# A change to a kernel

A Trainium2 kernel in Tile for eight cores. Each change is traced through the code before it is run; then its result is given, and at the end why.

## The inputs

From the reference program:

~~~python
D_MODEL = 2048
BATCH = 1
SEQ = 512
DEPTH = 1
HG_HEADS = 8
HG_DK = 128
HG_DV = 128
HG_FDIM = HG_HEADS * HG_DK
HG_WIDTH = HG_HEADS * HG_DV
HG_CHUNK = 64
NSA_HEADS = 16
NSA_KV = 4
NSA_HG = NSA_HEADS // NSA_KV
HEAD_DIM = 128
NSA_WIDTH = NSA_HEADS * HEAD_DIM
NSA_KVW = NSA_KV * HEAD_DIM
CMP_LEN = 32
CMP_STRIDE = 16
CMP_HIDDEN = 512
SEL_LEN = 64
SEL_TOPK = 16
WINDOW = 512
Q_BLOCK = 128
ROPE_THETA = 500000.0
ROT_DIM = HEAD_DIM // 4
EPS = 1e-6
IN_SPLITS = (HG_FDIM, HG_FDIM, HG_WIDTH, HG_WIDTH,
             NSA_WIDTH,
             NSA_KVW, NSA_KVW, NSA_KVW, NSA_KVW, NSA_KVW, NSA_KVW,
             3 * NSA_HEADS, NSA_WIDTH,
             2 * D_MODEL)
IN_COLS = sum(IN_SPLITS)
kernel_name = "hgrn2_nsa_gated_hybrid"
_first_inputs = setup_float32
_narrow_inputs = setup_float32
~~~

The reference program's inputs, by name, type and shape, before any split over the cores:

~~~text
x: bfloat16 [1, 512, 2048]
norm_w: bfloat16 [1, 2048]
w_in: bfloat16 [1, 2048, 15408]
hg_lb_logits: bfloat16 [2, 1024]
hg_norm_w: bfloat16 [1, 128]
cmp_k_pos: bfloat16 [1, 32, 128]
cmp_k_w1: bfloat16 [1, 4096, 512]
cmp_k_b1: bfloat16 [1, 512]
cmp_k_w2: bfloat16 [1, 512, 128]
cmp_v_pos: bfloat16 [1, 32, 128]
cmp_v_w1: bfloat16 [1, 4096, 512]
cmp_v_b1: bfloat16 [1, 512]
cmp_v_w2: bfloat16 [1, 512, 128]
w_branch_hg: bfloat16 [1, 1024, 2048]
w_branch_nsa: bfloat16 [1, 2048, 2048]
w_out: bfloat16 [1, 2048, 2048]
final_norm_w: bfloat16 [2048]
~~~

## The kernel

This version passes the check below.

~~~python
import numpy as np
from concourse import bass, mybir
BF = mybir.dt.bfloat16
F32 = mybir.dt.float32
ACT = mybir.ActivationFunctionType
ALU = mybir.AluOpType
AX = mybir.AxisListType
ALL8 = ("core_a", "core_b", "hbm")
HG_Q, HG_F, HG_I, HG_Z = 0, 1024, 2048, 3072
NQ, KCMP, KSLC, GATE, NZ, MG = 4096, 6144, 7168, 9216, 9264, 11312
NEG = -1e30
def input_shard_spec():
    return {
        "cmp_k_w1": (None, "hbm", ("core_a", "core_b")),
        "cmp_v_w1": (None, "hbm", ("core_a", "core_b")),
        "w_branch_hg": (None, None, ALL8),
        "w_branch_nsa": (None, None, ALL8),
        "w_out": (None, None, ALL8),
        "final_norm_w": (ALL8,),
    }
def _bf16(a):
    import ml_dtypes
    return np.ascontiguousarray(a, dtype=np.float32).astype(ml_dtypes.bfloat16)
def _bc(ap, dim, n):
    shape = list(ap.shape)
    assert shape[dim] == 1, shape
    shape[dim] = n
    return ap.broadcast_to(shape)
def _consts():
    p = np.arange(128)
    ident = np.eye(128)
    neg = np.where(p[None, :] > p[:, None], NEG, 0.0)
    masks = []
    for h in (1, 2, 4, 8, 16, 32, 64):
        u = np.arange(64)
        t = (u // h) * 2 * h + h + u % h
        masks.append(((p[:, None] // (2 * h)) == (t[None, :] // (2 * h))) & ((p[:, None] // h) % 2 == 0))
    masks = np.concatenate(masks, 1).astype(np.float64)
    cm = np.zeros((128, 4, 32))
    for qt in range(4):
        tt = qt * 128 + p[:, None]
        n = np.arange(32)[None, :]
        cm[:, qt] = (n < 31) & (n * 16 + 31 <= tt)
    cmneg = np.where(cm > 0, 0.0, NEG)
    early = ident
    late = np.concatenate([neg, masks, cmneg.reshape(128, 128), cm.max(2)], 1)
    inv = 500000.0 ** (-np.arange(0, 32, 2) / 32.0)
    ang = np.float32(np.arange(512))[None, :] * np.float32(inv)[:, None]
    c, sn = np.cos(ang), np.sin(ang)
    C, S = np.concatenate([c, c], 0), np.concatenate([-sn, sn], 0)
    keys, plain = np.stack([C, S], 1), np.stack([np.ones_like(C), np.zeros_like(S)], 1)
    rope = np.stack([keys, plain, keys * 128 ** -0.5]).astype(np.float32)
    nat = np.stack([keys, plain]).transpose(0, 3, 2, 1).reshape(2, 4, 128, 2, 32).transpose(0, 2, 3, 1, 4).astype(np.float32)
    return _bf16(early), _bf16(late), rope, np.ascontiguousarray(nat)
def kernel(tc, ins, outs):
    nc = tc.nc
    out = outs[0]
    w_in = ins["w_in"][0].rearrange("(k p) c -> p k c", p=128)
    early_np, late_np, rope_np, nat_np = _consts()
    early_d = nc.inline_tensor(early_np, name="c_early")
    late_d = nc.inline_tensor(late_np, name="c_late")
    rope_d = nc.inline_tensor(rope_np, name="c_rope")
    nat_d = nc.inline_tensor(nat_np, name="c_nat")
    SCALE = 128 ** -0.5
    from contextlib import ExitStack
    with ExitStack() as es:
        cp = es.enter_context(tc.sbuf_pool(name="cp", bufs=1))
        wk = es.enter_context(tc.sbuf_pool(name="wk", bufs=2))
        pm = es.enter_context(tc.psum_pool(name="pm", bufs=3))
        pq = es.enter_context(tc.psum_pool(name="pq", bufs=2))
        pt = es.enter_context(tc.psum_pool(name="pt", bufs=2))
        po = es.enter_context(tc.psum_pool(name="po", bufs=1))
        def T(shape, dt, name, tag=None, bufs=None):
            return cp.tile(shape, dt, name=name, tag=tag or name, bufs=bufs)
        def W(shape, dt, name, tag, bufs):
            return wk.tile(shape, dt, name=name, tag=tag, bufs=bufs)
        def fA(shape, name):
            return W(shape, F32, name, "fA", 3)
        xnT = [T([128, 4, 512], BF, f"xnT{c}", f"rx{c}") for c in range(4)]
        rsr = T([1, 2, 8, 64], BF, "rsr")
        cmpb = T([128, 10, 512], BF, "cmpb", "rc0")
        kvr = T([128, 8, 512], BF, "kvr", "rkva")
        kvs = T([128, 8, 512], BF, "kvs", "rkvb")
        hidr = T([128, 8, 2, 32], F32, "hidr")
        oga = T([128, 8, 512], BF, "oga")
        DEP = mybir.DependencyInfo(mybir.DependencyClass.Sync, mybir.DependencyReason.DATA)
        NOSYNC = mybir.DependencyInfo(mybir.DependencyClass.NoSync, mybir.DependencyReason.DATA)
        loads = []
        gate = []
        def after(inst, on):
            tc.add_manual_dep(inst.ins, on.ins.name, DEP, reason="load order")
        def D(out, in_):
            i = nc.sync.dma_start(out=out, in_=in_)
            if len(loads) >= 3:
                after(i, loads[-3])
            for g in gate:
                after(i, g)
            gate.clear()
            loads.append(i)
            return i
        D0 = nc.sync.dma_start
        D1 = nc.scalar.dma_start
        early = T([128, 128], BF, "early")
        nw16 = T([16, 128], BF, "nw16")
        ident = early[:, 0:128]
        xs = [T([128, 2048], BF, "xs0", "xs"), T([128, 2048], BF, "xs1", "xsn")]
        xs += [W([128, 2048], BF, f"xs{i}", "ot", 2) for i in (2, 3)]
        def xload(c):
            D0(out=xs[c][:].rearrange("p (t d) -> p t d", t=4),
               in_=ins["x"][0].rearrange("(t p) d -> p t d", p=128)[:, :, c * 512:(c + 1) * 512])
        xload(0)
        D0(out=early[:], in_=early_d[:, :])
        D1(out=nw16[:], in_=ins["norm_w"].rearrange("o (k p) -> (o k) p", p=128))
        pid_a = nc.scalar.partition_id()
        pid = nc.sync.partition_id()
        x64 = T([128, 1024], BF, "x64", "og2")
        D1(out=x64[:], in_=ins["x"][0, bass.ds(pid_a * 64, 64), :].rearrange("t (h d) -> (t h) d", h=2))
        pid_t = nc.tensor.partition_id()
        pid_v = nc.vector.partition_id()
        w_sw = T([128, 16, 256], BF, "w_sw", "wb", 3)
        for c in range(4):
            if c:
                xload(c)
            D0(out=w_sw[:, 4 * c:4 * c + 4, :], in_=w_in[:, 4 * c:4 * c + 4, bass.ds(pid * 256 + KSLC, 256)])
        vec = T([43, 128], BF, "vec")
        half = pid % 2
        def wload(name, pieces, split=2):
            n = sum(b for _, b in pieces)
            t = T([128, 16, n], BF, name, "ws" if n < 200 else "wb", 4 if n < 200 else 3)
            step = 16 // split
            for i in range(split):
                o = 0
                for base, width in pieces:
                    D(out=t[:, i * step:(i + 1) * step, o:o + width],
                      in_=w_in[:, i * step:(i + 1) * step, bass.ds(base, width)])
                    o += width
            return t
        mhalf = T([128, 1], F32, "mhalf")
        nc.gpsimd.memset(mhalf[:], -0.5)
        def rsqrt(dst, src, scale, shape):
            tmp = fA(list(shape), "rs_tmp")
            nc.vector.tensor_scalar(out=tmp[:], in0=src, scalar1=scale, scalar2=1e-6, op0=ALU.mult, op1=ALU.add)
            nc.gpsimd.tensor_tensor(out=dst, in0=tmp[:], in1=mhalf[0:shape[0], :].broadcast_to(list(shape)), op=ALU.pow)
        cst = {}
        def open_cc(bufs, sems):
            if "cm" in cst:
                cst["cm"].__exit__(None, None, None)
            cst["cm"] = tc.collective(replica_groups=[list(range(8))], shared_outs=[t[:] for t in bufs], sems=sems)
            cst["cc"] = cst["cm"].__enter__()
            cst["sems"] = iter(cst["cc"].sems)
        open_cc([rsr, cmpb, kvr, hidr, oga], 5)
        def bcast(dst, src, pat, acq=None, **kw):
            s, cc = next(cst["sems"]), cst["cc"]
            if kw.get("a2a"):
                inc = cc.remote_dma_broadcast_einops(dst, src, remote_sem=s, rearrange=pat)
            else:
                inc = cc.remote_dma_broadcast_einops(dst, src, remote_sem=s, repeat=pat)
            cst["trig"] = next(i for i in reversed(nc.cur_bb.bb.instructions) if "RemoteDMABroadcast" in type(i).__name__)
            cc.wait_inc(s, inc, acquire=[acq if acq is not None else dst])
        epst = T([128, 1], F32, "epst")
        nc.gpsimd.memset(epst[:], 1e-6)
        def rstd_act(dst, src, scale, n):
            nc.scalar.activation(dst, src, ACT.Sqrt, bias=epst[0:n, :], scale=scale)
            nc.vector.reciprocal(out=dst, in_=dst)
        zt = T([128, 512], BF, "zt", "og")
        nc.vector.memset(zt[:], 0.0)
        wps = pm.tile([128, 512], F32, name="mm")
        for _ in range(8):
            nc.tensor.matmul(wps[:], zt[:, 0:128], zt[:], start=True, stop=True)
        wact = T([128, 1], F32, "wact")
        nc.scalar.activation(wact[:], zt[:, 0:1], ACT.Tanh)
        onesb = T([128, 128], BF, "onesb")
        nc.gpsimd.memset(onesb[:], 1.0)
        ones1 = onesb[:, 0:1]
        nwp = pt.tile([128, 16], BF, name="tr")
        nc.tensor.transpose(nwp[:], nw16[:], ident[0:16, 0:16])
        nwT = T([128, 16], F32, "nwT")
        nc.vector.tensor_copy(out=nwT[:], in_=nwp[:])
        e64 = T([128, 64], BF, "e64")
        ev = ident.rearrange("p (t h) -> p t h", h=2)
        nc.vector.tensor_tensor(out=e64[:], in0=ev[:, :, 0], in1=ev[:, :, 1], op=ALU.add)
        swps = [pm.tile([128, 512], F32, name="mm") for _ in range(2)]
        def xtrans(c):
            xv = xs[c][:].rearrange("p (t d) -> p t d", t=4)
            for j in range(4):
                k = c * 4 + j
                tp = (pt, pq)[k % 2].tile([128, 4, 128], BF, name=("tr", "sq")[k % 2])
                for tt in range(4):
                    nc.tensor.transpose(tp[:, tt, :], xv[:, tt, j * 128:(j + 1) * 128], ident)
                tv = tp[:].rearrange("p a b -> p (a b)")
                if k % 2:
                    nc.scalar.activation(xnT[c][:, j, :], tv, ACT.Copy, scale=nwT[:, k:k + 1])
                else:
                    nc.vector.tensor_scalar(out=xnT[c][:, j, :], in0=tv, scalar1=nwT[:, k:k + 1], scalar2=None, op0=ALU.mult)
        swp = [t[:].rearrange("p (t c) -> p t c", t=2) for t in swps]
        swl = [None, None]
        def sw_mm(c):
            for k in range(4 * c, 4 * c + 4):
                for tt in range(4):
                    b = tt // 2
                    m = nc.tensor.matmul(swp[b][:, tt % 2, :], xl(k, tt), w_sw[:, k, :], start=(k == 0 and tt % 2 == 0),
                                         stop=(k == 15 and tt % 2 == 1))
                    if swl[b] is not None:
                        tc.add_manual_dep(m.ins, swl[b].ins.name, NOSYNC, reason="one accumulation group of the bank")
                    swl[b] = m
        def xr(k):
            return xnT[k // 4][:, k % 4, :]
        def xl(k, tt):
            return xnT[k // 4][:, k % 4, tt * 128:(tt + 1) * 128]
        xtrans(0)
        ss = T([128, 1], F32, "ss")
        nc.scalar.activation(x64[:], x64[:], ACT.Square, accum_out=ss[:])
        ssh = T([128, 1], BF, "ssh")
        nc.vector.tensor_copy(out=ssh[:], in_=ss[:])
        ssl = T([128, 1], BF, "ssl")
        nc.vector.tensor_tensor(out=ssl[:], in0=ss[:], in1=ssh[:], op=ALU.subtract)
        xtrans(1)
        sw_mm(0)
        rcol = po.tile([64, 1], F32, name="o")
        nc.tensor.matmul(rcol[:], e64[:], ssh[:], start=True, stop=False)
        nc.tensor.matmul(rcol[:], e64[:], ssl[:], start=False, stop=True)
        rsf = T([64, 1], F32, "rsf")
        rsqrt(rsf[:], rcol[:], 1.0 / 2048, [64, 1])
        xtrans(2)
        sw_mm(1)
        rhl = T([64, 2], BF, "rhl")
        nc.vector.tensor_copy(out=rhl[:, 0:1], in_=rsf[:])
        nc.vector.tensor_tensor(out=rhl[:, 1:2], in0=rsf[:], in1=rhl[:, 0:1], op=ALU.subtract)
        rrow = po.tile([1, 2, 64], F32, name="o")
        for a in range(2):
            nc.tensor.matmul(rrow[:, a, :], rhl[:, a:a + 1], ident[0:64, 0:64], start=True, stop=True)
        rss = T([1, 2, 64], BF, "rss")
        nc.vector.tensor_copy(out=rss[:], in_=rrow[:])
        bcast(rsr[:], rss[:], "R p a t -> S p a R t")
        xtrans(3)
        sw_mm(2)
        sw_mm(3)
        ropes = {}
        def rope_load(i, var):
            t = T([32, 2, 512], F32, f"rope{i}")
            D(out=t[:], in_=rope_d[2] if var is None else rope_d[bass.ds(var, 1), :, :, :].squeeze(0))
            ropes[i] = t
        w_f = wload("w_f", [(pid * 128 + HG_F, 128)])
        rnat = T([128, 2, 4, 32], F32, "rnat")
        D(out=rnat[:], in_=nat_d[bass.ds((pid // 2) % 2, 1), :, :, :, :].squeeze(0))
        D0(out=vec[0:1, :], in_=ins["hg_norm_w"][:, :])
        D0(out=vec[1:3, :], in_=ins["hg_lb_logits"][:, bass.ds(pid * 128, 128)])
        D0(out=vec[3:7, :], in_=ins["cmp_k_b1"][0].rearrange("(a b) -> a b", b=128))
        D0(out=vec[7:11, :], in_=ins["cmp_v_b1"][0].rearrange("(a b) -> a b", b=128))
        D0(out=vec[11:27, :], in_=ins["cmp_k_pos"][0, bass.ds(half * 16, 16), :])
        D0(out=vec[27:43, :], in_=ins["cmp_v_pos"][0, bass.ds(half * 16, 16), :])
        w_hq = wload("w_hq", [(pid * 128 + HG_Q, 128)])
        w_cmp = wload("w_cmp", [(pid * 128 + KCMP, 128)])
        rope_load(0, pid // 4)
        w_nq = wload("w_nq", [(pid * 256 + NQ, 256)])
        rope_load(2, None)
        w_v = wload("w_v", [(pid * 128 + HG_I, 128), (pid * 6 + GATE, 6)])
        late = T([128, 708], BF, "late")
        D(out=late[:], in_=late_d[:, :])
        neg = late[:, 0:128]
        masks = late[:, 128:576]
        cmneg = late[:, 576:704].rearrange("p (q n) -> p q n", q=4)
        seen = late[:, 704:708]
        w_hz = wload("w_hz", [(pid * 128 + HG_Z, 128)])
        w1 = []
        def w1load(nm):
            t = T([128, 16, 128], BF, nm + "s", "ws", 4)
            for i in range(2):
                D(out=t[:, 8 * i:8 * i + 8, :], in_=ins[nm][0].rearrange("(l d) h -> d l h", d=128)[:, 8 * i:8 * i + 8, :])
            w1.append(t)
        w1load("cmp_k_w1")
        w_nz = wload("w_nz", [(pid * 256 + NZ, 256)])
        w1load("cmp_v_w1")
        w2 = []
        for nm in ("cmp_k_w2", "cmp_v_w2"):
            t = T([128, 4, 128], BF, nm + "s")
            D(out=t[:], in_=ins[nm][0].rearrange("(q h) d -> h q d", h=128))
            w2.append(t)
        w_m0 = wload("w_m0", [(pid * 256 + MG, 256)])
        w_m1 = wload("w_m1", [(pid * 256 + MG + 2048, 256)])
        wbh = T([128, 8, 256], BF, "wbh", "ws", 4)
        D(out=wbh[:], in_=ins["w_branch_hg"][0].rearrange("(k p) c -> p k c", p=128))
        wbn = T([128, 16, 256], BF, "wbn", "wb", 3)
        D(out=wbn[:], in_=ins["w_branch_nsa"][0].rearrange("(k p) c -> p k c", p=128))
        wo = T([128, 16, 256], BF, "wo", "wb", 3)
        D(out=wo[:], in_=ins["w_out"][0].rearrange("(k p) c -> p k c", p=128))
        xres = T([128, 4, 256], BF, "xres")
        D(out=xres[:], in_=ins["x"][0].rearrange("(t p) c -> p t c", p=128)[:, :, bass.ds(pid * 256, 256)])
        fnw = T([128, 256], BF, "fnw")
        D(out=fnw[:], in_=_bc(ins["final_norm_w"].rearrange("(o c) -> o c", o=1), 0, 128))
        vps = pt.tile([128, 44], BF, name="tr")
        nc.tensor.transpose(vps[:, 0:43], vec[:], ident[0:43, 0:43])
        vT = T([128, 43], F32, "vT")
        nc.scalar.activation(vT[:], vps[:, 0:43], ACT.Copy)
        hgw = T([128, 1], F32, "hgw")
        nc.gpsimd.tensor_scalar(out=hgw[:], in0=vT[:, 0:1], scalar1=0.5, scalar2=None, op0=ALU.mult)
        lbd = T([128, 1], F32, "lbd")
        nc.gpsimd.tensor_sub(out=lbd[:], in0=vT[:, 1:2], in1=vT[:, 2:3])
        lbt = T([128, 1], F32, "lbt")
        nc.scalar.activation(lbt[:], lbd[:], ACT.Tanh, scale=0.5)
        fa = T([128, 1], F32, "fa")
        fb = T([128, 1], F32, "fb")
        nc.gpsimd.tensor_scalar(out=fa[:], in0=lbt[:], scalar1=0.25, scalar2=0.75, op0=ALU.mult, op1=ALU.add)
        nc.gpsimd.tensor_scalar(out=fb[:], in0=lbt[:], scalar1=-0.25, scalar2=0.25, op0=ALU.mult, op1=ALU.add)
        def projT(w, c0, n=128, name="mm", behind=None, at=11):
            ps = pm.tile([128, 512], F32, name=name)
            for k in range(16):
                i = nc.tensor.matmul(ps[0:n, :], w[:, k, c0:c0 + n], xr(k), start=(k == 0), stop=(k == 15))
                if behind and k == at:
                    tc.add_manual_dep(behind.ins, i.ins.name, NOSYNC, reason="its input is late")
            return ps
        def norm(ps):
            t = fA([128, 512], "nrm")
            nc.vector.tensor_tensor(out=t[:], in0=ps[:], in1=rbc[:], op=ALU.mult)
            return t
        def rope_evac(ps, dst, tC, tS, scale):
            ps = norm(ps)
            nc.scalar.activation(dst, ps[:], ACT.Copy, scale=scale)
            t1 = fA([32, 512], "t1")
            nc.gpsimd.tensor_tensor(out=t1[:], in0=ps[0:32, :], in1=tC, op=ALU.mult)
            t2 = fA([32, 512], "t2")
            nc.vector.stream_shuffle(out=t2[:], in_=ps[0:32, :], mask=[(m + 16) % 32 for m in range(32)])
            nc.vector.tensor_tensor(out=t2[:], in0=t2[:], in1=tS, op=ALU.mult)
            nc.vector.tensor_tensor(out=dst[0:32], in0=t1[:], in1=t2[:], op=ALU.add)
        rps = pq.tile([128, 512], F32, name="sq")
        rps3 = rps[:].rearrange("p (r t) -> p r t", r=8)
        for a in range(2):
            rmm = nc.tensor.matmul(rps3, onesb[0:1, :], rsr[:, a], start=(a == 0), stop=(a == 1))
        rbc = T([128, 512], F32, "rbc")
        nc.scalar.activation(rbc[:], rps[:], ACT.Copy)
        rst = T([128, 4], F32, "rst")
        rtp = po.tile([128, 4], F32, name="o")
        for tt in range(4):
            for a in range(2):
                nc.tensor.matmul(rtp[:, tt:tt + 1], rsr[:, a, 2 * tt:2 * tt + 2, :], onesb[0:1, 0:1], start=(a == 0), stop=(a == 1))
        nc.vector.tensor_copy(out=rst[:], in_=rtp[:])
        rsth = T([128, 4], F32, "rsth")
        nc.vector.tensor_scalar(out=rsth[:], in0=rst[:], scalar1=0.5, scalar2=None, op0=ALU.mult)
        z32 = T([128, 4, 2, 32], F32, "z32")
        knv = kvs[:, 0:4:2, :].rearrange("p u (t c) -> p t u c", t=4)
        for tt in range(4):
            v = swp[tt // 2][:, tt % 2, :].rearrange("p (u c) -> p u c", u=2)
            nc.scalar.activation(z32[:, tt], v[:, :, 0:32], ACT.Copy, scale=rst[:, tt:tt + 1])
            nc.scalar.activation(knv[:, tt], v, ACT.Copy, scale=rst[:, tt:tt + 1])
        zr = T([128, 4, 2, 32], F32, "zr")
        zt2 = T([128, 4, 2, 32], F32, "zt2")
        for a in range(2):
            sl, so = slice(16 * a, 16 * a + 16), slice(16 - 16 * a, 32 - 16 * a)
            nc.vector.tensor_tensor(out=zt2[:, :, :, sl], in0=z32[:, :, :, so], in1=_bc(rnat[:, 1, :, sl].unsqueeze(2), 2, 2), op=ALU.mult)
        nc.gpsimd.tensor_tensor(out=zr[:], in0=z32[:], in1=_bc(rnat[:, 0].unsqueeze(2), 2, 2), op=ALU.mult)
        nc.vector.tensor_tensor(out=knv[:, :, :, 0:32], in0=zr[:], in1=zt2[:], op=ALU.add)
        for i in range(2):
            nc.gpsimd.tensor_copy(out=kvs[:, 2 * i + 1, :], in_=kvs[:, 2 * i, :])
            nc.gpsimd.tensor_copy(out=kvs[:, 2 * i + 4:2 * i + 6, :], in_=kvs[:, 2 * i:2 * i + 2, :])
        bcast(kvr[:], kvs[:], "R p S t -> S p R t", a2a=True)
        ps = projT(w_f, 0)
        z = norm(ps)
        th = fA([128, 512], "th")
        nc.scalar.activation(th[:], z[:], ACT.Tanh, scale=0.5)
        HF = T([128, 2064], F32, "HF")
        Fp, Gs, kf, qf = (HF[:, 512 * i:512 * i + 512] for i in range(4))
        nfb = T([128, 1], F32, "nfb")
        nc.vector.tensor_scalar(out=nfb[:], in0=fb[:], scalar1=-1.0, scalar2=None, op0=ALU.mult)
        nc.scalar.activation(Fp[:], th[:], ACT.Identity, scale=fb[:], bias=fa[:])
        nc.scalar.activation(kf[:], th[:], ACT.Identity, scale=nfb[:], bias=fb[:])
        nc.gpsimd.memset(Gs[:], 1.0)
        kbf = T([128, 512], BF, "kbf")
        nc.scalar.activation(kbf[:], kf[:], ACT.Copy)
        ps = projT(w_hq, 0)
        nc.vector.tensor_tensor(out=qf[:], in0=ps[:], in1=rbc[:], op=ALU.mult)
        qbf = T([128, 512], BF, "qbf")
        nc.scalar.activation(qbf[:], qf[:], ACT.Copy)
        QK = []
        QKT = T([128, 9, 512], BF, "QKT")
        h = 1
        for l in range(9):
            t = QKT[:, l, :]
            def vw(a):
                return a[:].rearrange("p (b two h) -> p b two h", two=2, h=h)
            up, lo = vw(t)[:, :, 1, :], vw(t)[:, :, 0, :]
            nc.gpsimd.tensor_tensor(out=up, in0=vw(qf)[:, :, 1, :], in1=vw(Fp)[:, :, 1, :], op=ALU.mult)
            nc.vector.tensor_tensor(out=lo, in0=vw(kf)[:, :, 0, :], in1=vw(Gs)[:, :, 0, :], op=ALU.mult)
            QK.append(t)
            if l < 8:
                nb = 512 // (2 * h)
                fv, gv = vw(Fp), vw(Gs)
                nc.vector.tensor_tensor(out=gv[:, :, 0, :], in0=gv[:, :, 0, :],
                                        in1=_bc(fv[:, :, 1, h - 1:h], 2, h), op=ALU.mult)
                nc.vector.tensor_tensor(out=fv[:, :, 1, :], in0=fv[:, :, 1, :],
                                        in1=_bc(fv[:, :, 0, h - 1:h], 2, h), op=ALU.mult)
            h *= 2
        kcsb = T([128, 512], BF, "kcsb")
        ps = projT(w_cmp, 0)
        rope_evac(ps, kcsb[:], ropes[0][:, 0, :], ropes[0][:, 1, :], 1.0)
        nc.gpsimd.memset(cmpb[:, 0, :], 0.0)
        nc.gpsimd.memset(cmpb[:, 9, :], 0.0)
        bcast(cmpb[:, 1:9, :], kcsb[:], "R p t -> S p R t")
        nq = T([128, 2, 512], BF, "nq")
        for i in range(2):
            ps = projT(w_nq, i * 128)
            rope_evac(ps, nq[:, i, :], ropes[2][:, 0, :], ropes[2][:, 1, :], SCALE)
        hv = T([128, 4, 128], BF, "hv")
        gates = T([128, 4, 6], F32, "gates")
        for e in range(2):
            for o in (0, 16):
                nc.gpsimd.tensor_copy(out=cmpb[:, 9 * e, o:o + 16], in_=vT[:, 11 + 16 * e:27 + 16 * e])
        half_t = pid_t % 2
        hsrc = T([128, 4, 2, 2, 32], F32, "hsrc", "mine")
        for tt in range(4):
            ps = pm.tile([128, 512], F32, name="mm")
            for k in range(16):
                nc.tensor.matmul(ps[:, 0:134], xl(k, tt), w_v[:, k, :], start=(k == 0), stop=(k == 15))
            nc.scalar.activation(hv[:, tt, :], ps[:, 0:128], ACT.Copy, scale=rst[:, tt:tt + 1])
            nc.scalar.activation(gates[:, tt, :], ps[:, 128:134], ACT.Tanh, scale=rsth[:, tt:tt + 1])
        gat = T([128, 4, 6], F32, "gat")
        nc.vector.tensor_scalar(out=gat[:], in0=gates[:], scalar1=1.0, scalar2=None, op0=ALU.add)
        gv0 = T([128, 4, 2], F32, "gv0")
        nc.vector.tensor_tensor(out=gv0[:], in0=gat[:].rearrange("p t (h b) -> p t h b", h=2)[:, :, :, 0],
                                in1=_bc(seen.unsqueeze(2), 2, 2), op=ALU.mult)
        hz = T([128, 512], BF, "hz")
        z = norm(projT(w_hz, 0))
        tz = fA([128, 512], "tz")
        nc.scalar.activation(tz[:], z[:], ACT.Tanh, scale=0.5)
        nc.vector.scalar_tensor_tensor(out=hz[:], in0=tz[:], scalar=1.0, in1=z[:], op0=ALU.add, op1=ALU.mult)
        PX = T([128, 6, 128], BF, "PX")
        ps = pq.tile([128, 512], F32, name="sq")
        pv = ps[:].rearrange("p (l t) -> p l t", l=4)
        nc.tensor.matmul(pv[:, 0, :], QK[7][:, 0:128], QK[7][:, 128:256], start=True, stop=True)
        nc.tensor.matmul(pv[:, 1:3, :], QK[8][:, 0:128], QK[8][:, 256:512], start=True, stop=True)
        nc.scalar.activation(PX[:, 0:3, :], pv[:, 0:3, :], ACT.Copy)
        ps = pq.tile([128, 512], F32, name="sq")
        pv = ps[:].rearrange("p (l t) -> p l t", l=4)
        nc.tensor.matmul(pv[:, 0:2, :], QK[8][:, 128:256], QK[8][:, 256:512], start=True, stop=True)
        nc.tensor.matmul(pv[:, 2, :], QK[7][:, 256:384], QK[7][:, 384:512], start=True, stop=True)
        nc.scalar.activation(PX[:, 3:6, :], pv[:, 0:3, :], ACT.Copy)
        ps = pq.tile([128, 512], F32, name="sq")
        for tt in range(4):
            sl = slice(tt * 128, (tt + 1) * 128)
            nc.tensor.matmul(ps[:, sl], kbf[:, sl], qbf[:, sl], start=True, stop=True)
        PD = T([128, 4, 128], BF, "PD")
        nc.vector.tensor_tensor(out=PD[:], in0=ps[:].rearrange("p (l t) -> p l t", l=4), in1=_bc(ident.unsqueeze(1), 1, 4),
                                op=ALU.mult)
        def upper(a, h):
            return a.rearrange("p (b two h) -> p b two h", two=2, h=h)[:, :, 1, :]
        Ps = []
        for tt in range(4):
            sl = slice(tt * 128, (tt + 1) * 128)
            P = T([128, 448], BF, f"P{tt}")
            ps = pq.tile([128, 512], F32, name="sq")
            for l in range(7):
                nc.tensor.matmul(ps[:, l * 64:(l + 1) * 64], QK[l][:, sl], upper(QK[l][:, sl], 1 << l), start=True, stop=True)
            nc.vector.tensor_tensor(out=P[:], in0=ps[:, 0:448], in1=masks, op=ALU.mult)
            Ps.append(P)
        oh = pm.tile([128, 512], F32, name="mm")
        chain = [nc.tensor.matmul(oh[:, 0:128], hv[:, 0, :], PD[:, 0, :], start=True, stop=False)]
        def pv_mm(*a, **kw):
            i = nc.tensor.matmul(*a, start=False, **kw)
            tc.add_manual_dep(i.ins, chain[-1].ins.name, NOSYNC, reason="one accumulation group of the bank")
            chain.append(i)
        for tt in range(1, 4):
            pv_mm(oh[:, tt * 128:(tt + 1) * 128], hv[:, tt, :], PD[:, tt, :], stop=False)
        pv_mm(oh[:, 128:512], hv[:, 0, :], PX[:, 0:3, :], stop=False)
        pv_mm(oh[:, 256:512], hv[:, 1, :], PX[:, 3:5, :], stop=False)
        pv_mm(oh[:, 384:512], hv[:, 2, :], PX[:, 5, :], stop=False)
        for tt in range(4):
            for l in range(7):
                pv_mm(upper(oh[:, tt * 128:(tt + 1) * 128], 1 << l), hv[:, tt, :], Ps[tt][:, l * 64:(l + 1) * 64],
                      stop=(tt == 3 and l == 6))
        okv = T([128, 4, 512], BF, "okv", "xsn")
        kvv = kvr[:].rearrange("p (kind h) t -> p kind h t", h=2)
        nc.vector.tensor_copy(out=okv[:].unsqueeze(2), in_=kvv[:, :, bass.ds(pid_v // 4, 1), :])
        vnat = [okv[:, 2 * b + 1, :].rearrange("p (t c) -> p t c", t=4) for b in range(2)]
        kT = T([128, 2, 512], BF, "kT")
        for b in range(2):
            tp = pt.tile([128, 4, 128], BF, name="tr")
            for kt in range(4):
                nc.tensor.transpose(tp[:, kt, :], okv[:, 2 * b, kt * 128:(kt + 1) * 128], ident)
            nc.scalar.activation(kT[:, b, :], tp[:].rearrange("p a b -> p (a b)"), ACT.Copy)
        on = [T([128, 2, 256], BF, f"on{i}") for i in range(2)]
        acc = T([128, 4, 256], F32, "acc", "rope0")
        ona = [T([128, 8, 2, 256], BF, f"ona{i}", f"rc{i}") for i in range(2)]
        nz = T([128, 2, 512], BF, "nz", "og2")
        mg = T([128, 4, 512], BF, "mg", "xs")
        mallt = [T([128, 2, 8, 2, 128], BF, f"mall{i}", f"rkv{'ab'[i]}") for i in range(2)]
        fint = [T([128, 2, 8, 129], F32, f"fint{i}", ("QKT", "HF")[i]) for i in range(2)]
        fin = [fint[i // 2][:, i % 2] for i in range(4)]
        mall = [mallt[i // 2][:, i % 2] for i in range(4)]
        plan, now = {}, [0]
        def at(delay, f):
            plan.setdefault(now[0] + delay, []).append(f)
        items = [(hf, hd, j, b) for hf in range(2) for hd in range(2) for j in range(2) for b in range(2)]
        st = [{} for _ in items]
        outp = {}
        def scores(n):
            hf, hd, j, b = items[n]
            qt = 2 * hf + j
            nk = (qt + 1) * 128
            sp = pq.tile([128, 512], F32, name="sq")
            q = nq[:, hd, qt * 128:(qt + 1) * 128]
            nc.tensor.matmul(sp[:, 0:nk], q, kT[:, b, 0:nk], start=True, stop=True)
            st[n].update(s=sp, nk=nk, qt=qt)
        def rowmax(n):
            sp, nk = st[n]["s"], st[n]["nk"]
            nc.vector.tensor_tensor(out=sp[:, nk - 128:nk], in0=sp[:, nk - 128:nk], in1=neg, op=ALU.add)
            m = W([128, 1], F32, "m", "m", 4)
            nc.vector.tensor_reduce(out=m[:], in_=sp[:, 0:nk], axis=AX.X, op=ALU.max, negate=True)
            st[n]["m"] = m
        def expo(n):
            sp, nk = st[n]["s"], st[n]["nk"]
            p = W([128, 512], BF, "p", "p", 3)
            l = W([128, 1], F32, "l", "l", 4)
            nc.scalar.activation(p[:, 0:nk], sp[:, 0:nk], ACT.Exp, bias=st[n]["m"][:], accum_out=l[:])
            st[n].update(p=p, l=l)
        def weights(n):
            hf, hd, j, b = items[n]
            gi = hd * 3 + 1 + b
            r = W([128, 1], F32, "r", "r", 4)
            nc.vector.reciprocal(out=r[:], in_=st[n]["l"][:])
            d = W([128, 128], BF, "dw", "dw", 3)
            nc.gpsimd.tensor_scalar(out=d[:], in0=ident, scalar1=r[:], scalar2=gat[:, st[n]["qt"], gi:gi + 1],
                                    op0=ALU.mult, op1=ALU.mult)
            st[n]["d"] = d
        def flip(n):
            tp = pt.tile([128, 4, 128], F32, name="tr")
            for kt in range(st[n]["qt"] + 1):
                nc.tensor.matmul(tp[:, kt, :], st[n]["p"][:, kt * 128:(kt + 1) * 128], st[n]["d"][:], start=True, stop=True)
            st[n]["tp"] = tp
        def flipped(n):
            k = st[n]["qt"] + 1
            pT = W([128, 4, 128], BF, "pT", "pT", 3)
            nc.scalar.activation(pT[:, 0:k], st[n]["tp"][:, 0:k], ACT.Copy)
            st[n]["pT"] = pT
        def values(n):
            hf, hd, j, b = items[n]
            if (j, b) == (0, 0):
                outp[hf, hd] = po.tile([128, 256], F32, name="o")
            op_ = outp[hf, hd]
            qt = st[n]["qt"]
            for kt in range(qt + 1):
                nc.tensor.matmul(op_[:, j * 128:(j + 1) * 128], vnat[b][:, kt, :], st[n]["pT"][:, kt, :],
                                 start=(b == 0 and kt == 0), stop=(b == 1 and kt == qt))
            if (j, b) == (1, 1):
                nc.scalar.activation(acc[:, 2 * hf + hd, :], op_[:], ACT.Copy)
        def gated(ps, dst):
            tz = fA([128, 512], "tz")
            def first():
                z = norm(ps)
                at(1, lambda: nc.scalar.activation(tz[:], z[:], ACT.Tanh, scale=0.5))
                at(2, lambda: nc.vector.scalar_tensor_tensor(out=dst, in0=tz[:], scalar=1.0, in1=z[:], op0=ALU.add, op1=ALU.mult))
            at(1, first)
        def merge_gate(ps, i):
            def first():
                z = norm(ps)
                at(1, lambda: nc.scalar.activation(mg[:, i, :], z[:], ACT.Tanh, scale=0.5))
            at(2, first)
        def hidden_out(lpv, i):
            g0 = 1 - i
            pc = 0 if i == 0 else 4
            def out():
                for d in range(2):
                    nc.scalar.activation(hsrc[:, :, d, i, 0:31], lpv[:, g0:g0 + 4, :], ACT.Copy)
                    nc.scalar.activation(hsrc[:, :, d, i, 31:32], _bc(lpv[:, pc:pc + 1, 0:1], 1, 4), ACT.Copy)
                if i:
                    bcast(hidr[:], hsrc[:].rearrange("p g d k n -> p (g d) k n"), "R p S k n -> S p R k n", a2a=True)
            at(1, out)
        def filler():
            for u in FILL:
                if u[0] == "n":
                    i = int(u[1])
                    lps = (pt.tile([128, 512], F32, name="tr") if i else po.tile([128, 256], F32, name="o"))
                    lpv = lps[:, 0:155].rearrange("p (g n) -> p g n", g=5)
                    cv = cmpb[:, 5 * i:5 * i + 5, bass.ds(half_t * 16, 496)].rearrange("p g (n i) -> p g n i", i=16)
                    ps = pm.tile([128, 512], F32, name="mm")
                    for k in range(16):
                        nc.tensor.matmul(ps[:], w_nz[:, k, i * 128:(i + 1) * 128], xr(k), start=(k == 0), stop=(k == 15))
                        nc.tensor.matmul(lpv, w1[i][:, k, :], cv[:, :, :, k], start=(k == 0), stop=(k == 15))
                        if k == 15:
                            hidden_out(lpv, i)
                            gated(ps, nz[:, i, :])
                        yield
                else:
                    i = int(u[1])
                    ps = pm.tile([128, 512], F32, name="mm")
                    for k in range(16):
                        nc.tensor.matmul(ps[:], (w_m0, w_m1)[i // 2][:, k, (i % 2) * 128:(i % 2) * 128 + 128], xr(k),
                                         start=(k == 0), stop=(k == 15))
                        if k == 15:
                            merge_gate(ps, i)
                        yield
        fl = filler()
        def fill(n):
            for _ in range(n):
                next(fl, None)
        hg = {}
        def hg0():
            hg["osq"] = T([128, 512], BF, "osq", "PX")
            nc.scalar.activation(hg["osq"][:], oh[:], ACT.Square)
        def hg1():
            ops = pt.tile([128, 4], F32, name="tr")
            for tt in range(4):
                nc.tensor.matmul(ops[:, tt:tt + 1], hg["osq"][:, tt * 128:(tt + 1) * 128], ones1, start=True, stop=True)
            ors = T([128, 4], F32, "ors")
            rsqrt(ors[:], ops[:], 1.0 / 128, [128, 4])
            hg["dg"] = T([128, 4, 128], BF, "dgh", "PD")
            nc.gpsimd.tensor_tensor(out=hg["dg"][:], in0=_bc(ident.unsqueeze(1), 1, 4), in1=_bc(ors[:].unsqueeze(2), 2, 128),
                                    op=ALU.mult)
        def hg2():
            rp = pt.tile([128, 512], F32, name="tr")
            nc.tensor.matmul(rp[:], onesb[:], hg["dg"][:], start=True, stop=True)
            hzr = fA([128, 512], "hzr")
            nc.vector.scalar_tensor_tensor(out=hzr[:], in0=hz[:], scalar=hgw[:], in1=rp[:], op0=ALU.mult, op1=ALU.mult)
            og = T([128, 512], BF, "og")
            nc.vector.tensor_tensor(out=og[:], in0=hzr[:], in1=oh[:], op=ALU.mult)
            bcast(oga[:], og[:], "R p t -> S p R t")
        hr = hidr[:].rearrange("p (q d) k n -> p q d k n", d=2)
        hx = T([128, 4, 2, 32], F32, "hx")
        hx2 = T([128, 4, 2, 32], F32, "hx2")
        hid = T([128, 4, 3, 32], BF, "hid")
        kc = T([128, 32], BF, "kc")
        vc = T([64, 128], BF, "vc")
        sc = T([128, 4, 2, 32], F32, "sc")
        scb = T([128, 4, 2, 32], BF, "scb")
        scT = T([64, 4, 128], BF, "scT")
        cp_ = {}
        def c0():
            pre = T([128, 4, 2, 32], F32, "pre")
            nc.vector.tensor_tensor(out=pre[:], in0=hr[:, :, 0], in1=hr[:, :, 1], op=ALU.add)
            b1 = vT[:, 3:11].rearrange("p (k q) -> p q k", k=2)
            pb = T([128, 4, 2], F32, "pb")
            nc.vector.tensor_tensor(out=pb[:], in0=pre[:, :, :, 31], in1=b1, op=ALU.add)
            nc.vector.tensor_tensor(out=hx[:], in0=pre[:], in1=_bc(pb[:].unsqueeze(3), 3, 32), op=ALU.add)
        def c0s():
            nc.scalar.activation(hx2[:], hx[:], ACT.Square, scale=0.044715 ** 0.5)
        def c0y():
            nc.vector.scalar_tensor_tensor(out=hx2[:], in0=hx2[:], scalar=1.0, in1=hx[:], op0=ALU.add, op1=ALU.mult)
        def c0a():
            nc.scalar.activation(hx2[:], hx2[:], ACT.Tanh, scale=0.7978845608028654)
        def c1():
            nc.vector.scalar_tensor_tensor(out=hid[:, :, 0:2, :], in0=hx2[:], scalar=1.0, in1=hx[:], op0=ALU.add, op1=ALU.mult)
            nc.vector.tensor_copy(out=hid[:, :, 2, :], in_=hid[:, :, 1, :])
        def c2():
            ps = pt.tile([128, 512], F32, name="tr")
            for q in range(4):
                nc.tensor.matmul(ps[:, 0:32], w2[0][:, q, :], hid[:, q, 0, :], start=(q == 0), stop=(q == 3))
            for q in range(4):
                nc.tensor.matmul(ps[0:64, 128:256], hid[:, q, 1:3, :], w2[1][:, q, :], start=(q == 0), stop=(q == 3))
            nc.vector.tensor_scalar(out=kc[:], in0=ps[:, 0:32], scalar1=0.5, scalar2=None, op0=ALU.mult)
            nc.vector.tensor_scalar(out=vc[:], in0=ps[0:64, 128:256], scalar1=0.5, scalar2=None, op0=ALU.mult)
        def c3():
            ps = pt.tile([128, 512], F32, name="tr")
            sv = ps[:, 0:256].rearrange("p (q h n) -> p q h n", q=4, h=2)
            for qt in range(4):
                for hd in range(2):
                    nc.tensor.matmul(sv[:, qt, hd, :], nq[:, hd, qt * 128:(qt + 1) * 128], kc[:], start=True, stop=True)
            nc.vector.tensor_tensor(out=sc[:], in0=sv, in1=_bc(cmneg.unsqueeze(2), 2, 2), op=ALU.add)
            mx = T([128, 4, 2], F32, "mx")
            nc.vector.tensor_reduce(out=mx[:], in_=sc[:], axis=AX.X, op=ALU.max)
            nc.vector.tensor_tensor(out=sc[:], in0=sc[:], in1=_bc(mx[:].unsqueeze(3), 3, 32), op=ALU.subtract)
        def c3a():
            nc.scalar.activation(sc[:], sc[:], ACT.Exp)
        def c4():
            lsum = T([128, 4, 2], F32, "lsum")
            nc.vector.tensor_reduce(out=lsum[:], in_=sc[:], axis=AX.X, op=ALU.add)
            nc.vector.reciprocal(out=lsum[:], in_=lsum[:])
            nc.vector.tensor_tensor(out=lsum[:], in0=lsum[:], in1=gv0[:], op=ALU.mult)
            nc.vector.tensor_tensor(out=scb[:], in0=sc[:], in1=_bc(lsum[:].unsqueeze(3), 3, 32), op=ALU.mult)
        def c5():
            tp = pt.tile([64, 4, 128], BF, name="tr")
            for qt in range(4):
                nc.tensor.transpose(tp[:, qt, :], scb[:, qt], ident)
            nc.vector.tensor_copy(out=scT[:], in_=tp[:])
        def finish(hf):
            for hd in range(2):
                av = acc[:, 2 * hf + hd, :]
                ps = pt.tile([128, 256], F32, name="tr")
                nc.tensor.matmul(ps[:], vc[hd * 32:hd * 32 + 32, :], scT[hd * 32:hd * 32 + 32, 2 * hf:2 * hf + 2, :],
                                 start=True, stop=True)
                nc.vector.tensor_tensor(out=av, in0=ps[:], in1=av, op=ALU.add)
                nc.vector.scalar_tensor_tensor(out=on[hf][:, hd, :], in0=av, scalar=0.25,
                                               in1=nz[:, hd, hf * 256:(hf + 1) * 256], op0=ALU.mult, op1=ALU.mult)
            bcast(ona[hf][:], on[hf][:], "R p j t -> S p R j t")
        N = len(items)
        FILL = ("n0", "n1", "m0", "m1", "m2", "m3")
        STEPS = {-3: [hg0], -1: [hg1], 1: [hg2], 9: [c0], 10: [c0y], 11: [c1], 12: [lambda: open_cc([*ona, *mallt, *fint], 10)], 13: [c3], 14: [c4],
                 16: [lambda: finish(0)], 19: [lambda: finish(1)]}
        PRE = {10: c0s, 11: c0a, 14: c3a}
        AFTER = {12: c2, 15: c5}
        for n, fs in STEPS.items():
            plan.setdefault(n, []).extend(fs)
        with tc.manual_schedule(engines={mybir.EngineType.DVE, mybir.EngineType.Activation, mybir.EngineType.PE,
                                         mybir.EngineType.Pool}):
            for n in range(-3, N + 16):
                now[0] = n
                if 0 <= n - 3 < N:
                    values(n - 3)
                if 0 <= n - 2 < N:
                    flip(n - 2)
                if 0 <= n < N:
                    scores(n)
                if 0 <= n - 2 < N:
                    flipped(n - 2)
                if n in PRE:
                    PRE[n]()
                if 0 <= n - 1 < N:
                    weights(n - 1)
                if 0 <= n < N:
                    rowmax(n)
                    expo(n)
                for f in plan.get(n, ()):
                    f()
                fill(4)
                if n in AFTER:
                    AFTER[n]()
            fill(99)
            for n in range(N + 16, N + 20):
                now[0] = n
                for f in plan.get(n, ()):
                    f()
        m1s = {}
        def branch_hg(tp, hs=(0, 1)):
            ph = pq.tile([128, 2, 2, 128], F32, name="sq")
            for h in hs:
                ts = slice((2 * tp + h) * 128, (2 * tp + h) * 128 + 128)
                for ct in range(2):
                    cs = slice(ct * 128, ct * 128 + 128)
                    for r in range(8):
                        nc.tensor.matmul(ph[:, h, ct, :], wbh[:, r, cs], oga[:, r, ts], start=(r == 0), stop=(r == 7))
            for h in hs:
                tt = 2 * tp + h
                m1s[tt] = W([128, 2, 128], F32, "m1", "m1", 4)
                nc.vector.scalar_tensor_tensor(out=m1s[tt][:], in0=mg[:, 0:2, tt * 128:tt * 128 + 128], scalar=1.0, in1=ph[:, h],
                                               op0=ALU.add, op1=ALU.mult)
        def branch(tt):
            hf, js = tt // 2, slice((tt % 2) * 128, (tt % 2) * 128 + 128)
            ts = slice(tt * 128, tt * 128 + 128)
            pn = pt.tile([128, 2, 128], F32, name="tr")
            m1 = m1s[tt]
            for ct in range(2):
                cs = slice(ct * 128, ct * 128 + 128)
                for r in range(8):
                    for j in range(2):
                        nc.tensor.matmul(pn[:, ct, :], wbn[:, 2 * r + j, cs], ona[hf][:, r, j, js],
                                         start=(r == 0 and j == 0), stop=(r == 7 and j == 1))
            m2 = fA([128, 2, 128], "m2")
            nc.vector.scalar_tensor_tensor(out=m2[:], in0=mg[:, 2:4, ts], scalar=1.0, in1=pn[:], op0=ALU.add, op1=ALU.mult)
            mer = W([128, 2, 128], BF, "mer", "mer", 2)
            nc.vector.tensor_tensor(out=mer[:], in0=m1[:], in1=m2[:], op=ALU.add)
            bcast(mall[tt], mer[:], "R p c t -> S p R c t")
        ots = [W([128, 8, 256], BF, "ot", "ot", 2) for _ in range(2)]
        ots += [T([128, 8, 256], BF, "ot2", "xsn"), T([128, 8, 256], BF, "ot3", "xs")]
        def wout(tt):
            ps = pm.tile([128, 512], F32, name="mm")
            for r in range(8):
                for ct in range(2):
                    nc.tensor.matmul(ps[:, 0:256], mall[tt][:, r, ct, :], wo[:, 2 * r + ct, :],
                                     start=(r == 0 and ct == 0), stop=(r == 7 and ct == 1))
            hres = fA([128, 256], "hres")
            nc.vector.scalar_tensor_tensor(out=hres[:], in0=ps[:, 0:256], scalar=0.5, in1=xres[:, tt, :],
                                           op0=ALU.mult, op1=ALU.add)
            fs = T([128, 129], F32, f"fs{tt}")
            hsq = fA([128, 256], "hsq")
            nc.scalar.activation(hsq[:], hres[:], ACT.Square, accum_out=fs[:, 128:129])
            nc.vector.tensor_tensor(out=fs[:, 0:128].bitcast(BF), in0=hres[:], in1=fnw[:], op=ALU.mult)
            bcast(fin[tt][:], fs[:], "R p c -> S p R c")
        frs = [T([128, 1], F32, f"fr{i}") for i in range(4)]
        def pre(tt):
            st = wk.tile([128, 1], F32, name="st")
            nc.vector.tensor_reduce(out=st[:], in_=fin[tt][:, :, 128], axis=AX.X, op=ALU.add)
            rstd_act(frs[tt][:], st[:], 1.0 / 2048, 128)
        def post(tt):
            ot = ots[tt]
            fv = fin[tt][:].bitcast(BF)
            if tt == 3:
                for a, b, c in ((0, 3, 4), (4, 6, 8)):
                    nc.vector.tensor_scalar(out=ot[:, a:b], in0=fv[:, a:b, 0:256], scalar1=frs[tt][:], scalar2=None, op0=ALU.mult)
                    nc.scalar.activation(ot[:, b:c], fv[:, b:c, 0:256], ACT.Copy, scale=frs[tt][:])
                    nc.sync.dma_start(out=out[0, tt * 128:(tt + 1) * 128, a * 256:c * 256].rearrange("p (r c) -> p r c", c=256),
                                      in_=ot[:, a:c])
                return
            nc.vector.tensor_scalar(out=ot[:, 0:5], in0=fv[:, 0:5, 0:256], scalar1=frs[tt][:], scalar2=None, op0=ALU.mult)
            nc.scalar.activation(ot[:, 5:8], fv[:, 5:8, 0:256], ACT.Copy, scale=frs[tt][:])
            nc.sync.dma_start(out=out[0, tt * 128:(tt + 1) * 128, :].rearrange("p (r c) -> p r c", r=8), in_=ot[:])
        with tc.manual_schedule(engines={mybir.EngineType.DVE, mybir.EngineType.Activation, mybir.EngineType.PE,
                                         mybir.EngineType.Pool}):
            nc.scalar.activation(wact[:], mg[:, 3, 0:1], ACT.Sqrt, bias=epst[:], scale=0.0)
            branch_hg(0)
            branch(0)
            branch(1)
            wout(0)
            branch_hg(1)
            wout(1)
            branch(2)
            pre(0)
            post(0)
            branch(3)
            pre(1)
            post(1)
            wout(2)
            wout(3)
            pre(2)
            post(2)
            pre(3)
            post(3)
        cst["cm"].__exit__(None, None, None)
~~~

## The check

Each version is built for the chip and then run in the instruction-level simulator with its race detector on. The run must end, and the outputs must be finite and agree with the reference within bounds. A version can fail by a data race, a semaphore race, a deadlock, NaN or inf, wrong values, a read of memory that it has not written, or a refusal by the build. The simulator fills memory that was never written with NaN and refuses most reads of bytes that still belong to an earlier tile. Tile gives a tile its slot at its first write; tiles of one tag take their slots in the order in which the code first writes them, while other ready work may be reordered; a deadlock over slots is found when the kernel is built.

## Change 1, to the kernel above

~~~diff
--- before.py
+++ after.py
@@ -670,14 +670,14 @@
                 nc.tensor.transpose(tp[:, qt, :], scb[:, qt], ident)
             nc.vector.tensor_copy(out=scT[:], in_=tp[:])
         def finish(hf):
+            av = acc[:, 2 * hf:2 * hf + 2, :]
+            ps = pt.tile([128, 2, 256], F32, name="tr")
             for hd in range(2):
-                av = acc[:, 2 * hf + hd, :]
-                ps = pt.tile([128, 256], F32, name="tr")
-                nc.tensor.matmul(ps[:], vc[hd * 32:hd * 32 + 32, :], scT[hd * 32:hd * 32 + 32, 2 * hf:2 * hf + 2, :],
+                nc.tensor.matmul(ps[:, hd, :], vc[hd * 32:hd * 32 + 32, :], scT[hd * 32:hd * 32 + 32, 2 * hf:2 * hf + 2, :],
                                  start=True, stop=True)
-                nc.vector.tensor_tensor(out=av, in0=ps[:], in1=av, op=ALU.add)
-                nc.vector.scalar_tensor_tensor(out=on[hf][:, hd, :], in0=av, scalar=0.25,
-                                               in1=nz[:, hd, hf * 256:(hf + 1) * 256], op0=ALU.mult, op1=ALU.mult)
+            nc.vector.tensor_tensor(out=av, in0=ps[:], in1=av, op=ALU.add)
+            nc.vector.scalar_tensor_tensor(out=on[hf][:], in0=av, scalar=0.25, in1=nz[:, :, hf * 256:(hf + 1) * 256],
+                                           op0=ALU.mult, op1=ALU.mult)
             bcast(ona[hf][:], on[hf][:], "R p j t -> S p R j t")
         N = len(items)
         FILL = ("n0", "n1", "m0", "m1", "m2", "m3")
@@ -786,17 +786,17 @@
             branch_hg(0)
             branch(0)
             branch(1)
+            branch_hg(1)
             wout(0)
-            branch_hg(1)
-            wout(1)
             branch(2)
             pre(0)
+            branch(3)
             post(0)
-            branch(3)
+            wout(1)
+            wout(2)
             pre(1)
+            wout(3)
             post(1)
-            wout(2)
-            wout(3)
             pre(2)
             post(2)
             pre(3)
~~~

### Trace

1. The diff by hunk.
 - Hunk 1, `finish`: the two per-head tiles `ps = pt.tile([128, 256], F32, name="tr")` become one `[128, 2, 256]` F32 tile of tag `tr`. Head `hd` writes `ps[:, hd, :]`. The add and the gating product each become one VectorE instruction over `acc[:, 2*hf:2*hf+2, :]`, `on[hf]` and `nz`.
 - Hunk 2, the tail schedule: `branch_hg(1)` moves before `wout(0)`, `wout(1)` moves behind `branch(3)` and `post(0)`, and `pre`/`post` interleave differently. It touches tags `sq`, `mm`, `tr`, `fA`, `m1`, `mer`, `ot` and the broadcast order of the ten-semaphore collective.

2. Shapes in hunk 1. For `hf=0`, `av = acc[:, 0:2, :]` is [128,2,256]; for `hf=1` it is `acc[:, 2:4, :]`. `ps` has the same shape, as do `on[hf]` and `nz[:, :, hf*256:(hf+1)*256]`. The add has one PSUM input, `ps`, and one SBUF input. The product has both tensor inputs in SBUF, starting at partition 0. These operands are legal.

3. PSUM size: 2 × 256 × 4 = 2048 bytes, exactly one bank. Head 0 covers bytes 0 to 1023 and head 1 bytes 1024 to 2047, so each matmul stays inside the bank.

4. Does the second `start=True` damage the first head? It clears the bank's written bits, not its data. Each head is one complete matmul, and nothing accumulates onto head 0 afterwards. The values survive that clear.

5. Which part of the array does each matmul use? For `hd=0` the operands are `vc[0:32, :]` and `scT[0:32, ...]`, with K = 32 on partitions 0–31. For `hd=1` they are `vc[32:64, :]` and `scT[32:64, ...]`, partitions 32–63. The row tiles are therefore 0 and 32. M is 128, so both outputs cover all four quadrants, with 256 columns each.

6. Can these two overlap, and in the same bank? The Trainium skill's TensorE page says that matmuls on distinct row groups run concurrently, starting about 4 ns apart. Both are adjacent on the PE queue; between them stands only the loop's next trip. Before the change, each `hd` took a fresh `tr` tile from a pool with `bufs=2`, hence another bank. Now both write the one bank of `ps`.

7. Does anything order them? The PSUM page states that different row tiles may not access one bank at the same time, that software must synchronise them, and that two such writes into one bank × quadrant raise a collision at four or more fp32 columns. These write 256 columns. Tile gives two TensorE instructions on a tile queue order only, which does not separate row tiles. `finish` contains no `add_manual_dep` between the matmuls and no intervening instruction on PE. Completion in program order still leaves both streaming together. The conflict stands, first at `finish(0)` on step 16 and again at `finish(1)` on step 19.

8. Are the inputs of `finish` ready? `acc` for half 0 is complete after item 7, at n = 10; half 1 after item 15, at n = 18, and `finish(1)` is at 19. `scT` comes from `c5` at n = 15. `nz` is produced by the filler, and its reads are tracked as data dependencies. Nothing new fails there.

9. Hunk 2, slots. `branch_hg(0)` and `branch_hg(1)` take the two `sq` slots; four `m1` tiles fit `bufs=4`. `mer` has two slots, and `branch(2)` needs only the first broadcast's source free. `wout` calls use `mm` with three slots, each evacuated by its own `hres` product. No cycle appears.

10. Hunk 2, broadcasts. The order becomes mall0, mall1, fin0, mall2, mall3, fin1, fin2, fin3. With ona0 and ona1 that is ten, matching `open_cc([...], 10)`, and `next` hands each its own semaphore. `pre(0)` follows `wout(0)`; `pre(1)` follows `wout(1)`; `pre(2)` and `pre(3)` follow their `wout`. All cores run the same order, so no wait precedes its sender.

11. Does `pre(0)` now race with the later write of fin1 in the same `fint[0]`? `fin[0]` is `fint[0][:, 0]` and `fin[1]` is `fint[0][:, 1]`, so the bytes are disjoint. The output tiles are still first written in the order `post(0)` to `post(3)`.

12. Weighing: the tail reorder holds up, and the merged arithmetic would give the same numbers. The merged PSUM tile puts two unsynchronised row tiles in one bank, adjacent on PE, on every core and in both halves. The forecast is a PSUM bank conflict reported as a data race at `finish(0)`.

Verdict before the run: it fails with a data race (chance of passing: 10 in 100).

### Result

The version failed with a data race.

~~~text
concourse.bass_interp.WorkerRaceCondition: Worker process crashed during simulation: 1 (exit code 1), 2 (exit code 1), 3 (exit code 1), 4 (exit code 1), 5 (exit code 1), 6 (exit code 1), 7 (exit code 1), 8 (exit code 1)
Worker 1 raised bass_rust.PsumBankConflict: PSUM bank conflict (core 0): PE WRITE(tr_1407) and the earlier PE WRITE(tr_1407) both use PSUM bank 6, partitions 0-31, and nothing orders them: the earlier instruction is PE instruction #1274 and engine PE is only synchronized with PE instructions through #1214. PSUM collision: two Tensor Engine matmuls from different row tiles (stationary operands at SBUF partitions 0 and 32, tiling mode 32x128) write the same PSUM bank quadrant (partitions 0-127 and 0-127) without ordering. The PE array runs different row tiles of one tiling mode concurrently; on  [cut]
Prior Instruction I-1408 :  PE Matmult wait:S[DVE_88]>=144 out=[dt.float32@tr_1407_set:[[512, 128], [1, 256]]] in=[dt.bfloat16@scT_882_set:[[512, 32], [1, 256]], dt.bfloat16@vc_879_set:[[128, 32], [1, 128]]] start_tensor_calc=True stop_tensor_calc=True tile_size=(32, 128) tile_position=(0, 0) ldweights=False  layer=timed_kernel
Current Instruction I-1409 :  PE Matmult out=[dt.float32@tr_1407_set+256:[[512, 128], [1, 256]]] in=[dt.bfloat16@scT_882_set+16384:[[512, 32], [1, 256]], dt.bfloat16@vc_879_set+4096:[[128, 32], [1, 128]]] start_tensor_calc=True stop_tensor_calc=True tile_size=(32, 128) tile_position=(32, 0) ldweights=False  update:S[PE_88]+=17 layer=timed_kernel
Prior Instruction Traceback:
File "kernel.py", line 710, in kernel
f()
File "kernel.py", line 685, in <lambda>
16: [lambda: finish(0)], 19: [lambda: finish(1)]}
File "kernel.py", line 676, in finish
nc.tensor.matmul(ps[:, hd, :], vc[hd * 32:hd * 32 + 32, :], scT[hd * 32:hd * 32 + 32, 2 * 
~~~

## Trying a fix

Step 7 found it: I-1408 at tile_position (0, 0) and I-1409 at (32, 0) are heads 0 and 1 in `tr_1407`, bank 6. Each head needs its own `tr` tile, so the add returns to per-head form; the merged product and the tail stay.

~~~diff
--- before.py
+++ after.py
@@ -672,9 +672,9 @@
         def finish(hf):
             av = acc[:, 2 * hf:2 * hf + 2, :]
-            ps = pt.tile([128, 2, 256], F32, name="tr")
             for hd in range(2):
-                nc.tensor.matmul(ps[:, hd, :], vc[hd * 32:hd * 32 + 32, :], scT[hd * 32:hd * 32 + 32, 2 * hf:2 * hf + 2, :],
+                ps = pt.tile([128, 256], F32, name="tr")
+                nc.tensor.matmul(ps[:], vc[hd * 32:hd * 32 + 32, :], scT[hd * 32:hd * 32 + 32, 2 * hf:2 * hf + 2, :],
                                  start=True, stop=True)
-            nc.vector.tensor_tensor(out=av, in0=ps[:], in1=av, op=ALU.add)
+                nc.vector.tensor_tensor(out=av[:, hd, :], in0=ps[:], in1=av[:, hd, :], op=ALU.add)
             nc.vector.scalar_tensor_tensor(out=on[hf][:], in0=av, scalar=0.25, in1=nz[:, :, hf * 256:(hf + 1) * 256],
                                            op0=ALU.mult, op1=ALU.mult)
~~~

Two live `tr` tiles occupy different banks, so the row tiles at 0 and 32 no longer meet in one. The pool's two slots suffice, since each add frees its tile. The merged product reads both halves of `acc` after both adds. The remaining risk is the reordered tail, which the first fault kept from running; its slots, send order and disjoint `fint[0]` halves recount cleanly, so a pass is likely. Chance of passing: 88 in 100.

The patched version passed the check.

The run confirms that a fresh `tr` tile per head ends the conflict and that both hunks as patched pass together; neither hunk was run alone, and the patched version was not run on a chip. The patch cures the fault and adds no order. It gives up the merged PSUM tile and the single add; the merged gating product and the whole tail order stay. The printed code shows no second place to mend.

## Why change 1 failed

The deciding rule is on the Trainium skill's PSUM page and is repeated in the message: different row tiles may not write one bank at the same time, and software must synchronise them. Queue order does not. The original kernel was protected by a new `tr` tile per head, since two live tiles never share a bank.

A chip would be harmed too: the page records a collision error, status 1004, from four fp32 columns per matmul upward. This kernel on a chip was not run.

The trace in hindsight. The forecast was right. Steps 5 to 7 decided it, and they hold. Step 3's 2 × 256 × 4 = 2048 bytes and step 8's items 7 and 15 at n = 10 and n = 18 recount correctly, and so do step 10's ten broadcasts (two `ona`, four `mall`, four `fin`).

The result shows the conflict at `finish(0)`. The patched version keeps change 1's tail order and passes, which bears out the conclusions of steps 9 to 11 in the simulator.

To carry over. When matmuls whose stationary operands start at different partition quadrants are merged into one PSUM tile, check whether their outputs share a bank and quadrant: disjoint columns and PE queue order do not separate row tiles.
